# A change to a kernel

A Trainium2 kernel in raw Bass. Each change is traced through the code before it is run; then its result is given, and at the end why.

## The inputs

From the reference program:

~~~python
D_MODEL = 1024
BATCH = 1
SEQ = 512
DEPTH = 2
CHUNK = 64
MIX_WIDTH = D_MODEL
ATT_HEADS = 8
ATT_HEAD_DIM = 64
ATT_WIDTH = ATT_HEADS * ATT_HEAD_DIM
LEFT_CHUNKS = 8
BAND = (LEFT_CHUNKS + 1) * CHUNK
REL_CLIP = 256
RET_HEADS = 4
RET_HEAD_DIM = 128
RET_WIDTH = RET_HEADS * RET_HEAD_DIM
SPLIT_WIDTHS = (ATT_WIDTH, ATT_WIDTH, ATT_WIDTH, ATT_WIDTH,
                RET_WIDTH, RET_WIDTH, RET_WIDTH, RET_WIDTH)
IN_WIDTH = sum(SPLIT_WIDTHS)
EPS = 1e-6
ROPE_BASE = 10000.0
NEG_INF = -1e30
N_A = DEPTH // 2
N_B = DEPTH - N_A
N_HEADS = 16
HEAD_DIM = D_MODEL // N_HEADS
D_FF = 2816
CONV_WIDTH = 31
Q_BLOCK = 128
RMS_EPS = 1e-6
LN_EPS = 1e-5
HALF_STEP = 0.5
_drawn_inputs = setup_inputs
def setup_inputs(seed=0):
    out = dict(first_inputs(seed))
    for name, value in second_inputs(seed + 1).items():
        if name != "x":
            out[name + "_2"] = value
    return out
def setup_inputs(seed=0):
    import zlib
    import numpy as np
    out = dict(_drawn_inputs(seed))
    spreads = {}
    factors = {'rel_bias': 6.923,
     'ffn1_norm_2': 4.979,
     'mix_norm_2': 4.387,
     'ffn2_norm_2': 5.97,
     'conv_b_pw1_2': 26.036,
     'conv_b_dw_2': 20.044,
     'conv_ln_g_2': 16.39,
     'conv_ln_b_2': 32.674,
     'conv_b_pw2_2': 22.935,
     'kv_norm_2': 17.345,
     'final_norm_2': 8.742}
    for name, (base, spread) in spreads.items():
        noise = np.random.default_rng([zlib.crc32(name.encode()), seed]).standard_normal(out[name].shape)
        drawn = base * np.exp(spread * noise) if base else spread * noise
        out[name] = __import__('jax').numpy.asarray(drawn.astype(out[name].dtype))
    for name, factor in factors.items():
        out[name] = (out[name] * factor).astype(out[name].dtype)
    return out
~~~

## The kernel

This version passes the check below. Parts that the changes do not touch are left out, as marked.

~~~python
import math
import numpy as np
import concourse.bass as bass
from concourse import mybir
P = 128
DEPTH = 2
D_MODEL = 1024
SEQ = 512
KD = D_MODEL // P
ST = SEQ // P
ATT_HEADS, ATT_DIM = 8, 64
ATT_PAIRS = ATT_HEADS // 2
# ... lines 13 to 15 left out
SB_HEADS, SB_DIM = 16, 64
# ... lines 17 to 19 left out
KF_HALF = KF // 2
# ... lines 21 to 26 left out
CB = P // SHIFTS
# ... lines 28 to 36 left out
CHUNK = 16 * P
# ... lines 38 to 50 left out
class Tally:
    def __init__(self, sem):
        self.sem, self.count, self.offset = sem, 0, 0
    def inc(self, instruction, by=1):
        instruction.then_inc(self.sem, by)
        self.count += by
    def now(self):
        return self.count + self.offset
class Loop:
    def __init__(self, eng, start, end, per):
        self.eng, self.start, self.end, self.per = eng, start, end, per
    def __enter__(self):
        self.before = {t: t.count for t in self.per}
# ... lines 64 to 68 left out
    def __exit__(self, *error):
        if error[0] is None:
            for t, m in self.per.items():
                assert t.count - self.before[t] == m, (t.count - self.before[t], m)
                t.count, t.offset = self.before[t] + (self.end - self.start) * m, 0
        return self.fori.__exit__(*error)
ATT_UNITS = ATT_PAIRS * ST
RET_PRODUCTS = 8 * 2 * KD
LEAD, SHARE = 4, 7
def products_at(step):
    return min(LEAD + SHARE * step, RET_PRODUCTS)
def step_of(products):
# ... lines 81 to 86 stand in the diff
        order += [(f"att_in{l}", 6, 3), (f"att_v{l}", 2, 0), (f"ret_in{l}", 6, 3), (f"ret_v{l}", 2, 0),
                  (f"out{l}", 4, 0)]
# ... lines 89 to 95 stand in the diff
        c, u = c + chunks, u + used
    first["end"] = c
    return order, first, uses
def build(nc, x_t, positions, vecs_d, bias_d, decay_d, w_feat, w_tok, w_out, w_up, w_down, w_pw1, w_pw2,
          w_k, w_v, w_q, w_o, out_t):
    f32, f32r, i32 = mybir.dt.float32, mybir.dt.float32r, mybir.dt.int32
    ALU, ACT, AX = mybir.AluOpType, mybir.ActivationFunctionType, mybir.AxisListType
    order, first, uses = plan()
    def sb(name, shape, dt=f32):
        return nc.alloc_sbuf_tensor(name, shape, dt)
    raw = sb("raw", [P, 2, CHUNK])
# ... lines 107 to 115 stand in the diff
    sq_sum = sb("sq_sum", [P, SEQ])
    rms_b = sb("rms_b", [P, SEQ])
    ident = sb("ident", [P, P])
    ones = sb("ones", [P, P])
    upto = sb("upto", [P, P])
# ... lines 121 to 139 left out
    def region(name, word, shape, dt=f32):
        assert word + math.prod(shape[1:]) <= words, name
        return nc.alloc_sbuf_tensor_at(name, shape, dt, offset=base + 4 * word)
# ... lines 143 to 152 left out
    ret_qk = region("ret_qk", 16384, [P, 8, SEQ])
    ret_v = region("ret_v", 20480, [P, ST, SEQ])
    pos_raw = region("pos_raw", 20480, [P, SEQ], i32)
    ret_masked = [region("ret_masked0", 0, [P, ST, SEQ]), region("ret_masked1", 2048, [P, ST, SEQ])]
    y_hi = region("y_hi", 4096, [P, KD, SEQ], f32r)
    y_lo = region("y_lo", 8192, [P, KD, SEQ], f32r)
    gain_rms = tmp[:, 5, :]
    def prob(i, e):
        return tmp[:, 2 + 2 * (i % 2) + e, :]
    conv_in = region("conv_in", 0, [P, KD, CONV_COLS])
    conv_out = region("conv_out", 4352, [P, KD, SEQ])
    taps_diag = region("taps_diag", 8448, [P, len(CONV_ON_PE), TAP_GROUPS, SHIFTS, CB])
# ... lines 165 to 184 stand in the diff
    ps = nc.alloc_psum_tensor("ps", [P, 8, SEQ], f32)
    k_spill = nc.dram_tensor("k_spill", [P, KD, SEQ], f32).ap()
    v_spill = nc.dram_tensor("v_spill", [P, ST, D_MODEL], f32).ap()
    def semaphore(name):
        return nc.alloc_semaphore(name)
    raw_full = [semaphore("raw_full0"), semaphore("raw_full1")]
    hi_ready = semaphore("hi_ready")
    lo_ready = semaphore("lo_ready")
    chunk_done = semaphore("chunk_done")
    banks_free = [semaphore("banks_free0"), semaphore("banks_free1")]
# ... lines 195 to 201 left out
    x_updated = semaphore("x_updated")
    x_split = semaphore("x_split")
    y_split = semaphore("y_split")
# ... lines 205 to 216 left out
    staged = semaphore("staged")
    tile_done = semaphore("tile_done")
# ... lines 219 to 245 left out
    shifts_made = [semaphore(f"shifts_made{m}") for m in range(len(CONV_ON_PE))]
    conv_done = semaphore("conv_done")
    conv_moved = semaphore("conv_moved")
    ln_sums = semaphore("ln_sums")
    ln_root = semaphore("ln_root")
# ... lines 251 to 256 stand in the diff
    sb_soft = semaphore("sb_soft")
    sb_arg = semaphore("sb_arg")
    sb_rounded = semaphore("sb_rounded")
    sb_summed = semaphore("sb_summed")
    sb_exp = semaphore("sb_exp")
    sb_values = semaphore("sb_values")
    stored = semaphore("stored")
    dve_link = semaphore("dve_link")
    act_link = semaphore("act_link")
    pool_link = semaphore("pool_link")
    norm_no = {n: i for i, n in enumerate(
        ["att_in0", "att_in1", "final_gain", "up0", "pw1", "ln", "up1", "k", "q", "up3", "final"])}
    sum_no = {n: i - (i > norm_no["ln"]) for n, i in norm_no.items()}
    updates = {"att_in1": 0, "final_gain": 8, "pw1": 16, "up1": 24, "k": 32, "q": 40, "up3": 48, "final": 56}
    split_no = {n: i for i, n in enumerate(
        ["att_in0", "att_in1", "up0", "pw1", "up1", "k", "up2", "q", "up3"])}
    y_no = {n: i for i, n in enumerate(["out0", "out1", "pw2", "o"])}
    gates_before, g = {}, 0
    for name, n in [("att_in0", 4), ("ret_in0", 4), ("att_in1", 4), ("ret_in1", 4), ("up0", KF), ("pw1", KD),
                    ("up1", KF), ("up2", KF), ("up3", KF)]:
        gates_before[name], g = g, g + n
    hidden_before = {f"up{n}": KF * n for n in range(4)}
    v_no = {n: i for i, n in enumerate(["att_v0", "ret_v0", "att_v1", "ret_v1", "v0", "v1"])}
    norm_of = {"att_in0": "att_in0", "ret_in0": "att_in0", "att_in1": "att_in1", "ret_in1": "att_in1",
# ... lines 281 to 286 stand in the diff
    phase_chunks = {name: n for name, n, _ in order}
    block_cm = nc.Block()
    block = block_cm.__enter__()
    @block.sync
    def _(sp):
        def stream(name, source, start=0, end=None):
            c0, w = first[name], width(name)
            def pair(i):
                for s in range(2):
                    if c0 or not isinstance(i, int) or i:
                        sp.wait_ge(lo_ready, c0 + 2 * i + s - 1)
                    sp.dma_start(raw[:, s, 0:w], source[2 * i + s, :, :]).then_inc(raw_full[s], 16)
# ... lines 299 to 306 left out
        sp.dma_start(raw[:, 0, :], w_feat[0, 0, :, :]).then_inc(raw_full[0], 16)
# ... lines 308 to 310 left out
        sp.dma_start(raw[:, 1, :], w_feat[0, 1, :, :]).then_inc(raw_full[1], 16)
# ... lines 312 to 361 left out
        sp.wait_ge(banks_free[0], uses["k"] + 2)
        sp.wait_ge(banks_free[1], uses["k"] + 2)
        sp.dma_start(k_spill, sb_k[:, :, :]).then_inc(spilled, 16)
# ... lines 365 to 368 left out
        sp.wait_ge(chunk_done, first["q"])
        sp.dma_start(sb_k[:, :, :], k_spill).then_inc(refilled, 16)
        sp.dma_start(sb_v[:, :, :], v_spill).then_inc(refilled, 16)
# ... lines 372 to 375 left out
        for k in range(KD):
            sp.wait_ge(x_updated, updates["final"] + KD + k + 1)
# ... lines 378 to 380 left out
    def _(pool):
        link = Tally(pool_link)
        def low_pair(name, i):
            w = width(name)
            for s in range(2):
# ... lines 386 to 393 stand in the diff
                low_pair(name, 0)
        def triangle(tile, compare, fill):
            nc.gpsimd.affine_select(out=tile, in_=tile, pattern=[[-1, P]], compare_op=compare, fill=fill,
                                    base=0, channel_multiplier=1).then_inc(consts_made, 1)
        link.inc(nc.gpsimd.memset(ident[:, :], 0.0))
        link.inc(nc.gpsimd.memset(upto[:, :], 1.0))
        link.inc(nc.gpsimd.memset(ones[:, :], 1.0))
        pool.wait_ge(pool_link, link.now())
        triangle(ident[:, :], ALU.not_equal, 1.0)
        triangle(upto[:, :], ALU.is_ge, 0.0)
        for l in range(DEPTH):
# ... lines 405 to 409 left out
        for n in range(2):
            low_parts(f"up{n}")
            low_parts(f"down{n}")
            if n == 0:
                low_pair("pw1", 0)
                pool.wait_ge(chunk_done, first["pw1"])
# ... lines 416 to 423 left out
                pool.wait_ge(lo_ready, first["pw2"] + 2)
                low_pair("pw2", 1)
        low_parts("k")
        low_parts("v0")
# ... lines 428 to 461 stand in the diff
    def _(act):
        link = Tally(act_link)
        def high_part(name, i, s, ahead=0):
            c = first[name] + 2 * i + s
            w = width(name)
            act.wait_ge(raw_full[s], 16 * (first[name] // 2 + i + 1))
            if first[name] or not isinstance(i, int) or i:
                act.wait_ge(chunk_done, c - 1)
            nc.scalar.activation(w_hi[:, s, 0:w], raw[:, s, 0:w], ACT.Copy).then_inc(hi_ready, 1)
        def norm_root(name):
            root_of(name)
            row_of(name)
# ... lines 474 to 481 left out
        def row_of(name):
            act.wait_ge(rms_row_done, sum_no[name] + 1)
            nc.scalar.activation(rms_b[:, :], ps[:, 7, :], ACT.Copy).then_inc(rms_ready, 1)
        def layer(name, finish, norm=False, second_rounded=False):
            at = phase_names.index(name)
            following = phase_names[at + 1] if at + 1 < len(phase_names) else None
            pairs = phase_chunks[name] // 2
            def pair(i, last=False, first_pair=False):
                if not (first_pair and second_rounded):
                    high_part(name, i, 1)
                rounded_ahead = first_pair and name == "up0"
                if rounded_ahead:
                    high_part(name, i + 1, 0)
                if norm and first_pair:
                    norm_root(name)
                if not first_pair:
                    finish(i, 0)
                if rounded_ahead:
                    pass
                elif not last:
                    high_part(name, i + 1, 0)
                elif following:
                    high_part(following, 0, 0)
                if first_pair:
                    finish(i, 0)
                finish(i, 1)
            pair(0, last=pairs == 1, first_pair=True)
            if pairs > 3:
                with act.Fori(1, pairs - 1) as i:
                    pair(i)
            elif pairs == 3:
                pair(1)
            if pairs > 1:
                pair(pairs - 1, last=True)
        def nothing(i, s):
            pass
        def square(norm, j, slot, apart=0):
            act.wait_ge(x_updated, updates[norm] + j + 1)
            act.wait_ge(squares_summed, KD * sum_no[norm] + j - apart)
            nc.scalar.activation(tmp[:, slot, :], x[:, j, :], ACT.Square).then_inc(squares_ready, 1)
        def squares_of_two(norm):
            def finish(i, s):
                square(norm, 4 * i + 2 * s, 4, 1 if i or s else 0)
                square(norm, 4 * i + 2 * s + 1, 5, 1)
            return finish
# ... lines 527 to 545 left out
        def values_by_token(name, target, bank=4):
            def finish(i, s):
                if s == 0:
                    return
                act.wait_ge(chunk_done, first[name] + 2)
                for t in range(ST):
                    ins = nc.scalar.activation(target[:, t, :], ps[:, bank + t, :], ACT.Copy,
                                               scale=rms_t[:, t:t + 1])
                ins.then_inc(v_ready, 1)
# ... lines 555 to 565 left out
        for l in range(DEPTH):
# ... lines 567 to 578 left out
            def att_exp(i, e):
                at, n = 2 * (i % 2) + e, P * (i % ST + 1)
# ... lines 581 to 584 left out
            def att_move(i, e):
# ... lines 586 to 589 left out
                nc.scalar.activation(prob(i, e)[:, 0:n], ps[:, 6, 0:n], ACT.Copy).then_inc(probs_moved, 1)
# ... lines 591 to 614 left out
            if l == DEPTH - 1:
# ... lines 616 to 623 left out
                nc.scalar.activation(gain_rms, ps[:, 7, :], ACT.Copy).then_inc(rms_ready, 1)
# ... lines 625 to 644 left out
        for j in range(KD):
# ... lines 646 to 649 left out
            nc.scalar.activation(ln_y_hi[:, j, :], conv_out[:, j, :], ACT.Copy).then_inc(ln_hi, 1)
        layer("pw2", squares_of_two("up1"), second_rounded=True)
        feed_forward(1, "k")
        layer("k", nothing, norm=True)
        for half in range(2):
            layer(f"v{half}", values_by_token(f"v{half}", sb_v[:, :, SEQ * half:SEQ * (half + 1)], 4 * half))
# ... lines 656 to 669 stand in the diff
            nc.scalar.activation(t, t, ACT.Exp, scale=-1.0).then_inc(act_link, 1)
        def sb_logs(u):
# ... lines 672 to 688 stand in the diff
    def _(dve):
        link = Tally(dve_link)
        def then(instruction):
            link.inc(instruction)
            dve.wait_ge(dve_link, link.now())
        def split(j, gain, count):
            g = col(gain, j)
            then(nc.vector.tensor_scalar(x_hi[:, j, :], x[:, j, :], g, None, ALU.mult))
            nc.vector.scalar_tensor_tensor(out=x_lo[:, j, :], in0=x[:, j, :], scalar=g,
                                           in1=x_hi[:, j, :].bitcast(f32), op0=ALU.mult,
                                           op1=ALU.subtract).then_inc(count, 1)
# ... lines 700 to 718 left out
        def pairs_of(name, body, per=None, done=0, start=0):
            n = phase_chunks[name] // 2
            if n - start > 2:
                with Loop(dve, start, n, {link: per} if per else {}) as i:
                    body(i)
            else:
                for i in range(start, n):
                    body(i)
        def scaled(name, target, tile0=0, factor=None):
            def body(i):
                for s in range(2):
                    dve.wait_ge(chunk_done, first[name] + 2 * i + s + 1)
                    for t in range(2):
                        out, src = target[:, tile0 + 4 * i + 2 * s + t, :], ps[:, 2 * s + t, :]
                        if factor is None:
                            ins = nc.vector.tensor_tensor(out, src, rms_b[:, :], ALU.mult)
                        else:
                            ins = nc.vector.scalar_tensor_tensor(out=out, in0=src, scalar=factor,
                                                                 in1=rms_b[:, :], op0=ALU.mult, op1=ALU.mult)
                    ins.then_inc(banks_free[s], 1)
            return body
        def gate_arguments(name, i, base_gate):
            for s in range(2):
                dve.wait_ge(chunk_done, first[name] + 2 * i + s + 1)
                for t in range(2):
                    ins = nc.vector.tensor_tensor(gates[:, 2 * s + t, :], ps[:, 2 * s + t, :], rms_b[:, :], ALU.mult)
                    ins.then_inc(gate_in, 1)
                dve.wait_ge(gate_in, base_gate + 2 * s + 2)
                nc.vector.memset(scratch, 0.0).then_inc(banks_free[s], 1)
        def wait_rms(norm):
            dve.wait_ge(rms_ready, sum_no[norm] + 1)
        def update_two(name, norm, bias_name=None, split_gain=None, gain=None):
            clear_sum(norm)
            dve.wait_ge(x_split, KD * split_no["up0" if gain else norm])
            for c in range(4):
                dve.wait_ge(chunk_done, first[name] + c + 1)
                for t in range(2):
                    j = 2 * c + t
                    src = ps[:, 2 * (c % 2) + t, :]
                    if bias_name:
                        ins = nc.vector.scalar_tensor_tensor(out=x[:, j, :], in0=src, scalar=col(bias_name, j),
                                                             in1=x[:, j, :], op0=ALU.add, op1=ALU.add)
                    else:
                        ins = nc.vector.tensor_tensor(x[:, j, :], src, x[:, j, :], ALU.add)
                    ins.then_inc(x_updated, 1)
                for t in range(2):
                    j = 2 * c + t
                    dve.wait_ge(x_updated, updates[norm] + j + 1)
# ... lines 767 to 774 left out
            dve.wait_ge(x_updated, updates[norm] + KD)
        def feed_forward(n, norm, next_norm, next_split, next_gain):
# ... lines 777 to 783 left out
            def up_pair(i):
                for s in range(2):
                    j = 2 * i + s
                    dve.wait_ge(chunk_done, first[up] + j + 1)
# ... lines 788 to 790 left out
                    nc.vector.tensor_tensor(tmp[:, 2 + s, :], ps[:, 2 * s + 1, :], rms_b[:, :], ALU.mult)\
                        .then_inc(banks_free[s], 1)
# ... lines 793 to 798 left out
            if n == 0:
                up_pair(0)
                for j in range(KD):
                    ins = nc.vector.tensor_tensor(x[:, j, :], x[:, j, :], gain_rms, ALU.mult)
# ... lines 803 to 834 left out
        for l in range(DEPTH):
# ... lines 836 to 896 left out
            def ret_rotated(n):
# ... lines 898 to 903 left out
                src, a, b = ps[:, 2 * s + t, :], tmp[:, 0, :], tmp[:, 1, :]
# ... lines 905 to 941 left out
            for i in range(RET_HEADS // 2):
# ... lines 943 to 962 left out
                for s in range(2):
# ... lines 964 to 969 left out
                    nc.vector.memset(scratch, 0.0).then_inc(y_split, 1)
# ... lines 971 to 988 left out
        def gate(j):
            s = j % 2
            dve.wait_ge(chunk_done, first[name] + j + 1)
            nc.vector.tensor_tensor(tmp[:, s, :], ps[:, 2 * s + 1, :], rms_b[:, :], ALU.mult)\
                .then_inc(gate_in, 1)
            nc.vector.tensor_tensor(tmp[:, 2 + s, :], ps[:, 2 * s, :], rms_b[:, :], ALU.mult)\
                .then_inc(banks_free[s], 1)
        def gated(j):
            s = j % 2
            dve.wait_ge(banks_free[s], uses[name] + j // 2 + 1)
# ... lines 999 to 1007 left out
        def low(name, c):
            if (name, c) == ("pw1", 2):
                dve.wait_ge(lo_ready, first["pw1"] + 2)
            dve.wait_ge(hi_ready, first[name] + c + 1)
            nc.vector.tensor_tensor(w_lo[:, c % 2, :], raw[:, c % 2, :], w_hi[:, c % 2, :].bitcast(f32),
                                    ALU.subtract).then_inc(lo_ready, 1)
        gated_at, sum_at = {}, [0, 0]
        def tap_of(j, tap):
            w = vecs[:, bass.ds(w_dw + CONV_WIDTH * j + tap, 1)]
            src, acc = conv_in[:, j, tap:tap + SEQ], [conv_out[:, j, :], tmp[:, 4, :]][tap % 2]
# ... lines 1018 to 1029 left out
            if tap == CONV_WIDTH - 1:
                dve.wait_ge(dve_link, link.now())
# ... lines 1032 to 1059 left out
        for j in range(KD):
            dve.wait_ge(ln_hi, j + 1)
            nc.vector.tensor_tensor(ln_y_lo[:, j, :], conv_out[:, j, :], ln_y_hi[:, j, :].bitcast(f32),
                                    ALU.subtract).then_inc(y_split, 1)
# ... lines 1064 to 1067 left out
        pairs_of("k", scaled("k", sb_k))
        dve.wait_ge(x_split, KD * split_no["up2"])
        for half in range(2):
            dve.wait_ge(chunk_done, first["v1"] + half + 1)
            for j in range(KD // 2 * half, KD // 2 * (half + 1)):
                split(j, "ffn1_norm1", x_split)
# ... lines 1074 to 1081 stand in the diff
            if u >= 6:
                dve.wait_ge(sb_soft, u - 5)
            nc.vector.tensor_scalar(tmp[:, u % 6, 0:n].bitcast(i32), ps[:, Z_BANK[u % 6], 0:n].bitcast(i32),
                                    0x7FFFFFFF, None, ALU.bitwise_and).then_inc(sb_abs, 1)
        def sb_softplus(u):
            n = SPAN[u % 8 // 2]
            dve.wait_ge(sb_log, u + 1)
            nc.vector.scalar_tensor_tensor(out=tmp[:, u % 6, 0:n], in0=ps[:, Z_BANK[u % 6], 0:n], scalar=0.0,
                                           in1=tmp[:, u % 6, 0:n], op0=ALU.max, op1=ALU.add)\
                .then_inc(sb_summed, 1)
        def sb_rounds(u):
# ... lines 1093 to 1097 left out
            nc.vector.tensor_copy(soft_hi[:, soft_span(u)], tmp[:, u % 6, 0:n]).then_inc(sb_rounded, 1)
        slots = SB_HEADS * ST // 2
        for i in range(slots + 3):
            if 1 <= i <= slots:
                sb_softplus(2 * (i - 1))
                sb_rounds(2 * (i - 1))
            if i < slots:
                sb_absolute(2 * i)
                sb_absolute(2 * i + 1)
# ... lines 1107 to 1119 stand in the diff
        feed_forward(3, "up3", "final", None, None)
        invert_root("final")
        wait_rms("final")
        for j in range(KD):
            nc.vector.scalar_tensor_tensor(out=x[:, j, :], in0=x[:, j, :], scalar=col("final_norm", j),
                                           in1=rms_b[:, :], op0=ALU.mult, op1=ALU.mult).then_inc(x_updated, 1)
    @block.tensor
    def _(pe):
        def product(out, hi, lo, src_hi, src_lo, start, stop):
            nc.tensor.matmul(out, hi, src_hi, start=start, stop=False, skip_group_check=True)
            nc.tensor.matmul(out, hi, src_lo, start=False, stop=False, skip_group_check=True)
            return nc.tensor.matmul(out, lo, src_hi, start=False, stop=stop, skip_group_check=True)
        def sum_over_features(source, bank, first_col, done):
            for c in range(ST):
                ins = nc.tensor.matmul(ps[:, bank, first_col + c:first_col + c + 1],
                                       source[:, P * c:P * (c + 1)], ones[:, 0:1], start=True, stop=True)
            ins.then_inc(done, 1)
        def rows_of(by_token, bank, done):
            for c in range(ST):
                ins = nc.tensor.matmul(ps[:, bank, P * c:P * (c + 1)],
                                       by_token[:, c:c + 1].to_broadcast([P, P]), ident[:, :],
                                       start=True, stop=True)
            ins.then_inc(done, 1)
        def norm_sums(norm):
            pe.wait_ge(squares_summed, KD * (sum_no[norm] + 1))
            sum_over_features(sq_sum, 6, 0, sums_done)
        def norm_rows(norm):
# ... lines 1147 to 1152 stand in the diff
                    pe.wait_ge(split_count, split_base + k + 1)
# ... lines 1154 to 1160 stand in the diff
                    between[k]()
        def layer(name, norm=None, split_name=None, after_pair=None):
            def sums():
                norm_sums(norm)
            def rows():
                norm_rows(norm)
            fitted = [{}, {}]
            if norm == "att_in0":
                fitted = [{KD - 1: sums}, {2: rows}]
            elif norm == "up0":
                fitted = [{3: lambda: norm_sums("final_gain"), 6: lambda: norm_rows("final_gain")},
                          {4: sums, KD - 1: rows}]
            elif norm:
                fitted = [{KD - 2: sums}, {0: rows}]
            updated = updates.get("final_gain" if norm == "up0" else norm)
            two_a_chunk = norm in ("att_in1", "up0", "up1", "up3")
            def pair(i, first_pair=False):
                for s in range(2):
                    if not isinstance(uses[name] + i, int) or uses[name] + i:
                        pe.wait_ge(banks_free[s], uses[name] + i)
                    if first_pair and updated is not None:
                        pe.wait_ge(x_updated, updated + KD - (1 - s) * (2 if two_a_chunk else 1))
                    if first_pair and s == 0 and split_name:
                        two_tiles(name, i, s, x_split, KD * split_no[split_name], fitted[0])
                    elif first_pair and s:
                        two_tiles(name, i, s, between=fitted[1])
                    else:
                        two_tiles(name, i, s)
            pair(0, True)
            n = phase_chunks[name] // 2
            if n > 3 and after_pair is None:
                with pe.Fori(1, n) as i:
                    pair(i)
            else:
                for i in range(1, n):
                    pair(i)
                    if after_pair:
                        after_pair(i)
        def values_layer(name, bank=4, freed=None):
            for half in range(2):
                pe.wait_ge(lo_ready, first[name] + half + 1)
                for kk in range(KD // 2):
                    k, at = KD // 2 * half + kk, SEQ * kk
                    for t in range(ST):
                        if freed is not None and k == 0 and t % 2 == 0:
                            pe.wait_ge(banks_free[t // 2], freed)
                        tok = slice(P * t, P * (t + 1))
                        ins = product(ps[:, bank + t, :], x_hi[:, k, tok], x_lo[:, k, tok],
                                      w_hi[:, half, at:at + SEQ], w_lo[:, half, at:at + SEQ],
                                      k == 0, k == KD - 1)
                ins.then_inc(chunk_done, 1)
        def out_layer(name, next_norm, source=(x_hi, x_lo)):
            for c in range(4):
                if c < 2:
                    pe.wait_ge(banks_free[c], uses[name])
                else:
                    pe.wait_ge(x_updated, updates[next_norm] + 2 * (c - 1))
# ... lines 1218 to 1221 left out
        def down_layer(n, next_norm):
            name = f"down{n}"
            hidden = hidden_before[f"up{n}"]
            def tiles(i, first_pair=False):
                for s in range(2):
                    if first_pair:
                        pe.wait_ge(banks_free[s], uses[name])
                    else:
                        pe.wait_ge(x_updated, updates[next_norm] + 2 * i + s - 1)
                    for half in range(2):
                        pe.wait_ge(lo_ready, first[name] + 4 * i + 2 * s + half + 1)
                        if first_pair and s == 0:
                            pe.wait_ge(hidden_ready, hidden + KF_HALF * (half + 1))
                        for kk in range(KF_HALF):
                            k, at = KF_HALF * half + kk, P * kk
                            ins = product(ps[:, 2 * s, :], w_hi[:, half, at:at + P], w_lo[:, half, at:at + P],
                                          hid_hi[:, k, :], hid_lo[:, k, :], k == 0, k == KF - 1)
                        ins.then_inc(chunk_done, 1)
# ... lines 1240 to 1243 left out
        for l in range(DEPTH):
# ... lines 1245 to 1248 left out
            def ret_products(start, end):
                for n in range(start, end):
                    if n < 12 * KD:
                        name = f"ret_in{l}"
                        c, t, k = n // (2 * KD), n // KD % 2, n % KD
                        s, at = c % 2, KD * P * t + P * k
                        if n % (2 * KD) == 0:
                            pe.wait_ge(banks_free[s], uses[name] + c // 2)
                            pe.wait_ge(lo_ready, first[name] + c + 1)
                        ins = product(ps[:, 2 * s + t, :], w_hi[:, s, at:at + P], w_lo[:, s, at:at + P],
                                      x_hi[:, k, :], x_lo[:, k, :], k == 0, k == KD - 1)
                        if k == KD - 1:
                            ins.then_inc(chunk_done if t else tile_done, 1)
                    else:
                        name = f"ret_v{l}"
                        half, kk, t = n // (2 * KD) - 6, n // ST % ST, n % ST
                        k, at, tok = ST * half + kk, SEQ * kk, slice(P * t, P * (t + 1))
# ... lines 1266 to 1270 left out
                        ins = product(ps[:, t, :], x_hi[:, k, tok], x_lo[:, k, tok],
# ... lines 1272 to 1274 left out
            def att_scores(i):
# ... lines 1276 to 1282 left out
                for e in range(2):
                    rows = slice(ATT_DIM * e, ATT_DIM * (e + 1))
                    ins = nc.tensor.matmul(ps[:, 4 + e, 0:n], qk[rows, pair, P * qt:P * (qt + 1)],
                                           qk[rows, ATT_PAIRS + pair, 0:n], start=True, stop=True)
                ins.then_inc(scores_done, 1)
            def att_transposes(i, e):
# ... lines 1289 to 1291 left out
                for kt in range(i % ST + 1):
                    ins = nc.tensor.transpose(ps[:, 6, P * kt:P * (kt + 1)], score[:, i % 2, e, P * kt:P * (kt + 1)],
                                              ident[:, :])
                ins.then_inc(transposed, 1)
            def att_values(i):
# ... lines 1297 to 1300 left out
                for kt in range(qt + 1):
                    for e in range(2):
                        rows, at = slice(ATT_DIM * e, ATT_DIM * (e + 1)), P * pair + ATT_DIM * e
                        ins = nc.tensor.matmul(ps[rows, 7, P * qt:P * (qt + 1)], v_tok[:, kt, at:at + ATT_DIM],
                                               prob(i, e)[:, P * kt:P * (kt + 1)], start=kt == 0, stop=kt == qt,
                                               skip_group_check=True)
                ins.then_inc(values_done, 1)
# ... lines 1308 to 1323 left out
            for i in range(RET_HEADS // 2):
                h0 = RET_HEADS * l + 2 * i
                pe.wait_ge(y_split, KD * y_no[f"out{l}"] + 4 * i)
                def scores(s, kt):
                    if 4 * s + kt >= 2:
                        pe.wait_ge(masked_ready, ST * h0 + 4 * s + kt - 1)
# ... lines 1330 to 1332 left out
                def values(s):
                    pe.wait_ge(masked_ready, ST * (h0 + s + 1))
                    for kt in range(ST):
                        ins = nc.tensor.matmul(ps[:, 4 + s, P * kt:SEQ], ret_v[:, kt, P * (2 * i + s):P * (2 * i + s + 1)],
                                               ret_masked[s][:, kt, P * kt:SEQ], start=kt == 0, stop=kt == ST - 1,
                                               skip_group_check=True)
                    ins.then_inc(ret_values, 1)
# ... lines 1340 to 1356 left out
        def tile_taps(m):
# ... lines 1358 to 1361 left out
            for g in range(TAP_GROUPS):
                for b in range(SHIFTS):
                    ins = nc.tensor.matmul(ps[CB * b:CB * (b + 1), 4 + m % 2, :], taps_diag[:, m, g, b, :],
                                           shifted[:, m % SHIFT_RING, b, SHIFTS * g:SHIFTS * g + SEQ],
                                           start=g == 0, stop=g == TAP_GROUPS - 1, skip_group_check=True)
            ins.then_inc(conv_done, 1)
# ... lines 1368 to 1388 left out
        layer("up1", "up1", "up1")
        down_layer(1, "k")
        layer("k", "k", "k")
        pe.wait_ge(rms_ready, sum_no["k"] + 1)
        values_layer("v0", 0, uses["k"] + 2)
        values_layer("v1")
        pe.wait_ge(v_ready, v_no["v0"] + 1)
# ... lines 1396 to 1405 stand in the diff
            keys = slice(P * kt, P * (kt + 1))
            if r == 0:
                pe.wait_ge(staged, 2 * (pair + 1))
            if i >= 3:
                pe.wait_ge(sb_exp, 2 * (i - 3) + 2)
            for k_part, q_part in ((sb_qk_hi, sb_qk_hi), (sb_qk_hi, sb_qk_lo), (sb_qk_lo, sb_qk_hi)):
                for e in range(2):
                    rows = slice(SB_DIM * e, SB_DIM * (e + 1))
                    nc.tensor.matmul(ps[:, Z_BANK[(2 * i + e) % 6], 0:n], k_part[rows, st, 1, keys],
                                     q_part[rows, st, 0, P * kt:SEQ], start=k_part is q_part, stop=False,
# ... lines 1416 to 1419 left out
        def sb_arguments(u):
            pair, r, e = u // 8, u % 8 // 2, u % 2
            pe.wait_ge(sb_soft, u + 1)
            for later in range(r + 1):
                weights = neg_upto if later == r else neg_ones
                at = soft_span(8 * pair + 2 * later + e)
                for part in (soft_hi, soft_lo):
                    ins = nc.tensor.matmul(ps[:, Z_BANK[u % 6], P * (r - later):SPAN[r]], weights[:, :],
                                           part[:, at], start=False, stop=later == r and part is soft_lo,
                                           skip_group_check=True)
            ins.then_inc(sb_arg, 1)
        def sb_sums(u):
# ... lines 1432 to 1444 stand in the diff
                sb_arguments(2 * (i - 2))
                sb_arguments(2 * (i - 2) + 1)
            if i >= 3:
                sb_sums(2 * (i - 3))
                sb_sums(2 * (i - 3) + 1)
        out_layer("o", "up3", (o_hi, o_lo))
        layer("up3", "up3", "up3")
        down_layer(3, "final")
        norm_sums("final")
        norm_rows("final")
    block_cm.__exit__(None, None, None)
def kernel(**inputs):
# ... lines 1457 to 1482 left out
    def columns(v):
# ... lines 1484 to 1526 left out
~~~

## The check

Each version is built for the chip and then run in the instruction-level simulator with its race detector on. The run must end, and the outputs must be finite and agree with the reference within bounds. A version can fail by a data race, a semaphore race, a deadlock, NaN or inf, wrong values, a read of memory that it has not written, or a refusal by the build. The simulator fills memory that was never written with NaN and refuses most reads of bytes that still belong to an earlier tile. The race detector takes semaphore waits and drains, with what follows from them, as order. Queue order serves between TensorE's matmuls and transposes, except in the row-tile case below; on another engine it does not order a compute instruction's write after an earlier compute instruction's read, whatever the distance. It also counts as data races, when nothing orders them, two engines on one PSUM bank and 32-partition quadrant, reads included; two matmuls from different row tiles of one tiling mode into one bank and quadrant; and two Pool instructions in which different Q7 cores both read or both write the same 16 partitions, the cores being counted from each operand's start partition. A wait on an engine's compute instruction covers its earlier compute instructions. Most reads of SBUF or PSUM bytes last written under another tensor's name are refused, padding included.

## Change 1, to the kernel above

~~~diff
--- before.py
+++ after.py
@@ -81,6 +81,10 @@
     return max(0, -(-(products - LEAD - 3) // SHARE))
 def step_after(products):
     return max(0, -(-(products - LEAD) // SHARE))
+Q_SLOTS = 5 * KD // 2
+PIECES = 4
+SB_HIGHS = {4: 0, 6: 1, 8: 2, 10: 3, 13: 4, 15: 5, 17: 6, 19: 7, 21: 8, 23: 9, 25: 10, 27: 11}
+SB_LOWS = {i + 1: n for i, n in SB_HIGHS.items()}
 def plan():
     order = []
     for l in range(DEPTH):
@@ -89,7 +93,7 @@
     def ffn(n):
         return [(f"up{n}", KF, KF // 2), (f"down{n}", 2 * KD, 0)]
     order += ffn(0) + [("pw1", 8, 4), ("pw2", 4, 0)] + ffn(1) + [("k", 4, 2), ("v0", 2, 0), ("v1", 2, 0)]
-    order += ffn(2) + [("q", 4, 2), ("o", 4, 0)] + ffn(3)
+    order += ffn(2) + [("q", 4, 0), ("o", 4, 0)] + ffn(3)
     first, uses, c, u = {}, {}, 0, 0
     for name, chunks, used in order:
         first[name], uses[name] = c, u
@@ -107,9 +111,7 @@
     w_hi = sb("w_hi", [P, 2, CHUNK], f32r)
     w_lo = sb("w_lo", [P, 2, CHUNK], f32r)
     x = sb("x", [P, KD, SEQ])
-    hi_at = nc.sbuf_base
     x_hi = sb("x_hi", [P, KD, SEQ], f32r)
-    lo_at = nc.sbuf_base
     x_lo = sb("x_lo", [P, KD, SEQ], f32r)
     vecs = sb("vecs", [P, N_VECS])
     tmp = sb("tmp", [P, 6, SEQ])
@@ -165,20 +167,21 @@
     shifted = region("shifted", 13568, [P, SHIFT_RING, SHIFTS, SHIFTED])
     ln_y_hi = region("ln_y_hi", 0, [P, KD, SEQ], f32r)
     ln_y_lo = region("ln_y_lo", 12544, [P, KD, SEQ], f32r)
-    sb_q = region("sb_q", 0, [P, KD, SEQ])
-    sb_k = region("sb_k", 4096, [P, KD, SEQ])
-    sb_v = region("sb_v", 8192, [P, ST, D_MODEL])
-    sb_qk_hi = region("sb_qk_hi", 12288, [P, 2, 2, SEQ], f32r)
-    sb_qk_lo = region("sb_qk_lo", 14336, [P, 2, 2, SEQ], f32r)
-    stick = region("stick", 16384, [P, 6, SEQ])
+    sb_k = region("sb_k", 0, [P, KD, SEQ])
+    sb_v = region("sb_v", 4096, [P, ST, D_MODEL])
+    sb_qk_hi = region("sb_qk_hi", 8192, [P, 2, 2, SEQ], f32r)
+    sb_qk_lo = region("sb_qk_lo", 10240, [P, 2, 2, SEQ], f32r)
+    sb_q = region("sb_q", 12288, [P, 3, SEQ])
+    soft_hi = region("soft_hi", 13824, [P, 3328], f32r)
+    soft_lo = region("soft_lo", 17152, [P, 3328], f32r)
+    stick = region("stick", 20480, [P, 4, SEQ])
     o_hi = region("o_hi", 0, [P, KD, SEQ], f32r)
-    o_lo = region("o_lo", 4096, [P, KD, SEQ], f32r)
+    o_lo = region("o_lo", 4096, [P, ST, D_MODEL], f32r)
     Z_BANK = [0, 1, 2, 3, 6, 7]
+    VALUE_BANK = [4, 4, 4, 4, 4, 5, 4, 5]
     SPAN = [P * (r + 1) for r in range(ST)]
     SOFT_AT = [[[0, 128], [256, 512], [1536, 1920], [2304, 2816]],
                [[768, 896], [1024, 1280], [1536, 1920], [2304, 2816]]]
-    soft_hi = nc.alloc_sbuf_tensor_at("soft_hi", [P, 3328], f32r, offset=hi_at)
-    soft_lo = nc.alloc_sbuf_tensor_at("soft_lo", [P, 3328], f32r, offset=lo_at)
     def soft_span(u):
         pair, r, e = u // 8, u % 8 // 2, u % 2
         return slice(SOFT_AT[pair % 2][r][e], SOFT_AT[pair % 2][r][e] + SPAN[r])
@@ -251,6 +254,9 @@
     ln_hi = semaphore("ln_hi")
     spilled = semaphore("spilled")
     refilled = semaphore("refilled")
+    sb_q_ready = semaphore("sb_q_ready")
+    sb_high_pieces = semaphore("sb_high_pieces")
+    sb_low_pieces = semaphore("sb_low_pieces")
     sb_z = semaphore("sb_z")
     sb_abs = semaphore("sb_abs")
     sb_log = semaphore("sb_log")
@@ -281,6 +287,10 @@
                "up0": "up0", "pw1": "pw1", "up1": "up1", "k": "k", "v": "k", "up2": "k", "q": "q", "up3": "up3"}
     def col(name, j=0):
         return vecs[:, bass.ds(VCOL[name] + j, 1)]
+    def sb_piece(n):
+        name, c = (("q", 3), ("o", 0), ("o", 1))[n // PIECES]
+        at = CHUNK // PIECES * (n % PIECES)
+        return first[name] + c, c % 2, slice(at, at + CHUNK // PIECES), n % PIECES == PIECES - 1
     def width(name):
         return DOWN_CHUNK if name.startswith("down") else CHUNK
     phase_names = [name for name, _, _ in order]
@@ -386,8 +396,11 @@
                 pool.wait_ge(hi_ready, first[name] + 2 * i + s + 1)
                 nc.gpsimd.tensor_tensor(w_lo[:, s, 0:w], raw[:, s, 0:w], w_hi[:, s, 0:w].bitcast(f32),
                                         ALU.subtract).then_inc(lo_ready, 1)
-        def low_parts(name):
-            if phase_chunks[name] > 2:
+        def low_parts(name, start=0):
+            if start:
+                for i in range(start, phase_chunks[name] // 2):
+                    low_pair(name, i)
+            elif phase_chunks[name] > 2:
                 with pool.Fori(0, phase_chunks[name] // 2) as i:
                     low_pair(name, i)
             else:
@@ -428,34 +441,33 @@
         low_parts("v1")
         low_parts("up2")
         low_parts("down2")
-        low_parts("q")
+        low_pair("q", 0)
         def stage_sb(pair, part):
-            s, k, source = pair % 2, part % 2, (sb_q, sb_k)[part % 2]
+            s, k, source = pair % 2, part % 2, (sb_q[:, pair % 3, :], sb_k[:, pair, :])[part % 2]
+            if part == 0:
+                pool.wait_ge(sb_q_ready, pair + 1)
             if part == 0 and pair >= 2:
                 pool.wait_ge(sb_z, 8 * (pair - 1))
             if part < 2:
-                link.inc(nc.gpsimd.tensor_copy(sb_qk_hi[:, s, k, :], source[:, pair, :]))
+                link.inc(nc.gpsimd.tensor_copy(sb_qk_hi[:, s, k, :], source))
             else:
                 pool.wait_ge(pool_link, link.now())
-                nc.gpsimd.tensor_tensor(sb_qk_lo[:, s, k, :], source[:, pair, :],
+                nc.gpsimd.tensor_tensor(sb_qk_lo[:, s, k, :], source,
                                         sb_qk_hi[:, s, k, :].bitcast(f32), ALU.subtract).then_inc(staged, 1)
         def soft_low(u):
             pool.wait_ge(sb_rounded, u + 1)
             nc.gpsimd.tensor_tensor(soft_lo[:, soft_span(u)], tmp[:, u % 6, 0:SPAN[u % 8 // 2]],
                                     soft_hi[:, soft_span(u)].bitcast(f32), ALU.subtract).then_inc(sb_soft, 1)
-        pool.wait_ge(banks_free[0], uses["q"] + 1)
         pool.wait_ge(refilled, 32)
         for part in range(4):
             stage_sb(0, part)
         for part in range(4):
             stage_sb(1, part)
-        for s in range(2):
-            pool.wait_ge(banks_free[s], uses["q"] + 2)
         for u in range(SB_HEADS * ST):
             soft_low(u)
             if u % 8 < 4 and 2 <= u // 8 + 1 < SB_PAIRS:
                 stage_sb(u // 8 + 1, u % 8)
-        low_parts("o")
+        low_parts("o", 1)
         low_parts("up3")
         low_parts("down3")
     @block.scalar
@@ -656,14 +668,16 @@
         act.wait_ge(v_ready, v_no["v1"] + 1)
         act.dma_start(v_spill, sb_v[:, :, :]).then_inc(spilled, 16)
         feed_forward(2, "q")
-        layer("q", nothing, norm=True)
+        high_part("q", 0, 1)
+        norm_root("q")
+        high_part("q", 1, 0)
         nc.scalar.preload_act_table_set("natural_log_exp_and_others")
         def sb_weights(u):
             n = SPAN[u % 8 // 2]
             act.wait_ge(sb_arg, u + 1)
-            if u >= 6:
-                act.wait_ge(sb_values, u - 5)
-            nc.scalar.activation(stick[:, u % 6, 0:n], ps[:, Z_BANK[u % 6], 0:n], ACT.Exp).then_inc(sb_exp, 1)
+            if u >= 4:
+                act.wait_ge(sb_values, u - 3)
+            nc.scalar.activation(stick[:, u % 4, 0:n], ps[:, Z_BANK[u % 6], 0:n], ACT.Exp).then_inc(sb_exp, 1)
         def sb_decay(u):
             t = tmp[:, u % 6, 0:SPAN[u % 8 // 2]]
             act.wait_ge(sb_abs, u + 1)
@@ -672,17 +686,26 @@
             t = tmp[:, u % 6, 0:SPAN[u % 8 // 2]]
             act.wait_ge(act_link, u + 1)
             nc.scalar.activation(t, t, ACT.Ln, bias=1.0).then_inc(sb_log, 1)
+        def sb_high(n):
+            c, s, columns, last = sb_piece(n)
+            if n % PIECES == 0:
+                act.wait_ge(raw_full[s], 16 * (c // 2 + 1))
+                act.wait_ge(chunk_done, c - 1)
+            nc.scalar.activation(w_hi[:, s, columns], raw[:, s, columns], ACT.Copy)\
+                .then_inc(hi_ready if last else sb_high_pieces, 1)
         slots = SB_HEADS * ST // 2
         for i in range(slots + 2):
             if i < slots:
                 sb_decay(2 * i)
                 sb_decay(2 * i + 1)
+            if i in SB_HIGHS:
+                sb_high(SB_HIGHS[i])
             for e in range(2):
                 if i >= 2:
                     sb_weights(2 * (i - 2) + e)
                 if i < slots:
                     sb_logs(2 * i + e)
-        layer("o", squares_of_two("up3"))
+        layer("o", squares_of_two("up3"), second_rounded=True)
         feed_forward(3, "final")
         norm_root("final")
     @block.vector
@@ -1074,8 +1097,30 @@
         feed_forward(2, "k", "q", "q", "mix_norm1")
         invert_root("q")
         wait_rms("q")
-        pairs_of("q", scaled("q", sb_q, factor=SB_DIM ** -0.5))
-        dve.wait_ge(chunk_done, first["o"])
+        def sb_query(t):
+            if t < 2:
+                dve.wait_ge(chunk_done, first["q"] + 1)
+            elif t % 2:
+                dve.wait_ge(chunk_done, first["q"] + t // 2 + 1)
+            else:
+                dve.wait_ge(tile_done, 6 * DEPTH + t // 2)
+            if t >= 3:
+                dve.wait_ge(staged, 2 * (t - 2))
+            nc.vector.scalar_tensor_tensor(out=sb_q[:, t % 3, :], in0=ps[:, t if t < 2 else 5, :],
+                                           scalar=SB_DIM ** -0.5, in1=rms_b[:, :], op0=ALU.mult,
+                                           op1=ALU.mult).then_inc(sb_q_ready, 1)
+        def sb_low(n):
+            c, s, columns, last = sb_piece(n)
+            if last:
+                dve.wait_ge(hi_ready, c + 1)
+            else:
+                dve.wait_ge(sb_high_pieces, n - n // PIECES + 1)
+            nc.vector.tensor_tensor(w_lo[:, s, columns], raw[:, s, columns], w_hi[:, s, columns].bitcast(f32),
+                                    ALU.subtract).then_inc(lo_ready if last else sb_low_pieces, 1)
+        sb_query(0)
+        sb_query(1)
+        low("q", 2)
+        sb_query(2)
         def sb_absolute(u):
             n = SPAN[u % 8 // 2]
             dve.wait_ge(sb_z, u + 1)
@@ -1107,13 +1152,19 @@
             if 1 <= i <= slots:
                 sb_softplus(2 * (i - 1) + 1)
                 sb_rounds(2 * (i - 1) + 1)
+            if i in SB_LOWS:
+                sb_low(SB_LOWS[i])
+            if i % 4 == 3 and i < Q_SLOTS:
+                sb_query(3 + i // 4)
             if i >= 6 and i % 4 == 2:
                 pair = (i - 6) // 4
-                src = ps[:, 4 + pair % 2, :]
+                src = ps[:, VALUE_BANK[pair], :]
                 dve.wait_ge(sb_values, 8 * (pair + 1))
                 dve.wait_ge(staged, 2 * (pair + 1))
                 then(nc.vector.tensor_copy(o_hi[:, pair, :], src))
-                then(nc.vector.tensor_tensor(o_lo[:, pair, :], src, o_hi[:, pair, :].bitcast(f32),
+                by_token = "p (t n) -> p t n"
+                then(nc.vector.tensor_tensor(o_lo[:, :, P * pair:P * (pair + 1)], src.rearrange(by_token, t=ST),
+                                             o_hi[:, pair, :].bitcast(f32).rearrange(by_token, t=ST),
                                              ALU.subtract))
                 nc.vector.memset(scratch, 0.0).then_inc(y_split, 1)
         update_two("o", "up3", split_gain="ffn2_norm1")
@@ -1147,6 +1198,9 @@
             pe.wait_ge(rms_t_ready, sum_no[norm] + 1)
             rows_of(rms_t, 7, rms_row_done)
         def two_tiles(name, i, s, split_count=None, split_base=0, between={}, source=(x_hi, x_lo)):
+            hi_of, lo_of = (lambda k: source[0][:, k, :]), (lambda k: source[1][:, k, :])
+            if source[1] is o_lo:
+                lo_of = lambda k: o_lo[:, :, P * k:P * (k + 1)]
             pe.wait_ge(lo_ready, first[name] + 2 * i + s + 1)
             for k in range(KD):
                 if split_count is not None:
@@ -1154,7 +1208,7 @@
                 for t in range(2):
                     at = (KD * t + k) * P
                     ins = product(ps[:, 2 * s + t, :], w_hi[:, s, at:at + P], w_lo[:, s, at:at + P],
-                                  source[0][:, k, :], source[1][:, k, :], k == 0, k == KD - 1)
+                                  hi_of(k), lo_of(k), k == 0, k == KD - 1)
                 if k == KD - 1:
                     ins.then_inc(chunk_done, 1)
                 if k in between:
@@ -1396,10 +1450,26 @@
         layer("up2", None, "up2")
         down_layer(2, "q")
         pe.wait_ge(v_ready, v_no["v1"] + 1)
-        layer("q", "q", "q")
+        pe.wait_ge(banks_free[0], uses["q"])
+        pe.wait_ge(x_updated, updates["q"] + KD - 1)
+        two_tiles("q", 0, 0, x_split, KD * split_no["q"],
+                  {KD - 2: lambda: norm_sums("q"), KD - 1: lambda: norm_rows("q")})
+        def query_products(start, end):
+            for n in range(start, end):
+                c, t, k = 1 + n // (2 * KD), n // KD % 2, n % KD
+                s, at = c % 2, (KD * t + k) * P
+                if n % (2 * KD) == 0:
+                    pe.wait_ge(lo_ready, first["q"] + c + 1)
+                if k == 0 and n:
+                    pe.wait_ge(sb_q_ready, 2 + n // KD)
+                ins = product(ps[:, 5, :], w_hi[:, s, at:at + P], w_lo[:, s, at:at + P], x_hi[:, k, :],
+                              x_lo[:, k, :], k == 0, k == KD - 1)
+                if k == KD - 1:
+                    ins.then_inc(chunk_done if t else tile_done, 1)
+        query_products(0, KD)
         pe.wait_ge(rms_ready, sum_no["q"] + 1)
-        for s in range(2):
-            pe.wait_ge(banks_free[s], uses["q"] + 2)
+        pe.wait_ge(x_updated, updates["q"] + KD)
+        pe.wait_ge(sb_q_ready, 2)
         def sb_scores(i):
             pair, r = i // 4, i % 4
             kt, st, n = ST - 1 - r, pair % 2, SPAN[r]
@@ -1432,13 +1502,17 @@
             pair, r, e = u // 8, u % 8 // 2, u % 2
             kt, rows = ST - 1 - r, slice(SB_DIM * e, SB_DIM * (e + 1))
             pe.wait_ge(sb_exp, u + 1)
-            if u % 8 == 0 and pair >= 2:
-                pe.wait_ge(y_split, KD * y_no["o"] + pair - 1)
-            nc.tensor.matmul(ps[rows, 4 + pair % 2, P * kt:SEQ], sb_v[:, kt, SB_DIM * (u // 8 * 2 + e):SB_DIM * (u // 8 * 2 + e + 1)],
-                             stick[:, u % 6, 0:SPAN[r]], start=r == 0, stop=r == ST - 1,
+            if u % 8 == 0 and VALUE_BANK[pair] in VALUE_BANK[:pair]:
+                pe.wait_ge(y_split, KD * y_no["o"] + max(p for p in range(pair) if VALUE_BANK[p] == VALUE_BANK[pair]) + 1)
+            if u % 8 == 0 and VALUE_BANK[pair] == 5:
+                pe.wait_ge(sb_q_ready, KD)
+            nc.tensor.matmul(ps[rows, VALUE_BANK[pair], P * kt:SEQ], sb_v[:, kt, SB_DIM * (u // 8 * 2 + e):SB_DIM * (u // 8 * 2 + e + 1)],
+                             stick[:, u % 4, 0:SPAN[r]], start=r == 0, stop=r == ST - 1,
                              skip_group_check=True).then_inc(sb_values, 1)
         slots = SB_HEADS * ST // 2
         for i in range(slots + 3):
+            if i < Q_SLOTS:
+                query_products(KD + 2 * i, KD + 2 * i + 2)
             if i < slots:
                 sb_scores(i)
             if 2 <= i < slots + 2:
~~~

### Trace

1. The diff, hunk by hunk.
 - Constants: `Q_SLOTS = 20`, `PIECES = 4`, and the slot maps `SB_HIGHS`/`SB_LOWS`.
 - `plan`: "q" now uses 0 bank pairs.
 - SBUF: `sb_k` to word 0, `sb_v` to 4096, `sb_qk_*` to 8192/10240, `sb_q` a ring of 3 at 12288, `soft_*` at 13824/17152, `stick` with 4 slots at 20480, `o_lo` by token at 4096.
 - PSUM: `VALUE_BANK`, with bank 5 shared with the query products.
 - Semaphores: `sb_q_ready`, `sb_high_pieces`, `sb_low_pieces`, and the helper `sb_piece`.
 - Pool: `low_parts("q")` becomes `low_pair("q", 0)`; `stage_sb` waits `sb_q_ready`; the two `banks_free` waits go; "o" starts at pair 1.
 - Scalar: q chunks 0 to 2 are rounded whole; q chunk 3 and o chunks 0 and 1 in pieces; `stick` goes to `u % 4`.
 - Vector: `sb_query`, `sb_low`, `low("q", 2)`; the token-wise `o_lo` write.
 - Tensor: `two_tiles` reads `o_lo` by token; `query_products` is spread over slots; new bank waits in `sb_sums`.

2. Space. `stick` ends at 20480 + 4·512 = 22528, the same word where `ret_v` (20480 + 4·512) ends in the passing code. `soft_lo` ends at 17152 + 3328 = 20480. `sb_q` spans 12288 to 13824. The new attention regions do not overlap each other, and the end is already proven legal.

3. Does `o_lo` over `sb_v` destroy values still needed? Pair p writes `o_lo[:, :, P*p:P*(p+1)]`, the same bytes as `sb_v` columns of heads 2p and 2p+1. Vector first waits `sb_values, 8 * (pair + 1)`, so those columns have had their last read. `o_hi[:, p, :]` covers `sb_k[:, p, :]`, and `staged, 2 * (pair + 1)` covers its staging. Closed by those two waits.

4. Does the `sb_q` ring lose a pair? For t = 3 the wait is `staged` ≥ 2, pair 0 wholly staged; for t = 7 it is ≥ 10, pair 4. Each matches slot t − 3. Pool's read of pair t waits `sb_q_ready` ≥ t + 1. Closed.

5. Bank 5 by hand. `query_products(0, 8)` is tile 2. Slot i issues products 8+2i and 9+2i, so tile 3 ends in slot 3, where Vector runs `sb_query(3)`. Product 16 (slot 4) waits `sb_q_ready` ≥ 4, meaning tile 3 was read. Slot 19 ends with product 47, tile 7, and `sb_query(7)` is in slot 19. Pair 5's first value product is in slot 23 and waits `sb_q_ready` ≥ 8. Pair 7 waits for pair 5's `y_split`; pair 6 waits for pair 4's. These orders close without a cycle.

6. Pieces. For n = 4 Vector waits `sb_high_pieces` ≥ 4 − 1 + 1 = 4; three non-last pieces precede it, so the count is right. q chunk 3 is finished by Vector in slot 11, and Tensor first needs it at product 32, n = 8 + 24, slot 12. Scalar's slot-4 wait is `chunk_done` ≥ first + 2, given by Tensor in slot 3. No deadlock there.

7. `lo_ready` now has two incrementing engines inside phase q. Let F be `first["q"]`. Pool makes chunks 0 and 1 in `low_pair("q", 0)`, raising the count to F + 1 and F + 2. Vector makes chunk 2 by `low("q", 2)`, meant to raise it to F + 3. Can Vector's increment come before Pool's for chunk 1?
 - `low` waits `hi_ready, first[name] + c + 1`, that is F + 3. Its extra wait `dve.wait_ge(lo_ready, first["pw1"] + 2)` applies only when `(name, c) == ("pw1", 2)`, so it is skipped for q.
 - Scalar's rounding of chunk 2, `high_part("q", 1, 0)`, waits `raw_full[0]` and `chunk_done` ≥ F + 1, chunk 0 only.
 - The raw DMA of chunk 2 waits `lo_ready, c0 + 2 * i + s - 1` = F + 1, again chunk 0.
 - Tensor's chunk 0 in `two_tiles` waits `lo_ready` ≥ F + 1. The two norm calls in `between` come before `query_products(0, KD)`, whose `lo_ready` ≥ F + 2 is Tensor's first wait touching chunk 1.

8. Could Vector inherit the order elsewhere? Before `low("q", 2)` it runs `wait_rms("q")`, `sb_query(0)` and `sb_query(1)`. The first depends on Scalar's row copy after Tensor's `norm_rows`, all before Tensor's F + 2 wait. Both queries wait only `chunk_done` ≥ F + 1. `sb_query(2)`, which would follow chunk 1's products, comes after `low`. No printed wait on this path carries Pool's second q increment to Vector.

9. Consequence. With Pool slow on chunk 1, chunk 0's increment plus Vector's chunk-2 increment make F + 2. Tensor's wait for chunk 1, `pe.wait_ge(lo_ready, first["q"] + c + 1)`, is then met while `w_lo[:, 1, :]` is unfinished. The sync queue's wait for chunk 3, also F + 2, can be met likewise and overwrite `raw[:, 1]` under Pool's read. The Trainium skill's overview says engines run in parallel and synchronize only through semaphores, so Pool being likely earlier is no order. Different increments can meet one wait, although the usual timing gives Pool the lead and right values.

10. The other handoffs. Vector's chunk 3 comes after its own chunk 2, and Scalar's slot-4 wait on chunk 1's products brings in Pool's increment. Back to Pool at o chunk 2: its high part needs o chunk 0 finished, and Tensor reaches that only after `y_split` increments that follow `sb_low` in slot 28. That handoff is ordered.

11. Weighing. The ring, bank, alias and piece counts close. The q chunk 1 to chunk 2 handoff on `lo_ready` stays open on the printed lines, independently of run timing. A data race is its possible companion, but with usual timing the unordered increments are met first. The forecast is a semaphore race.

Verdict before the run: it fails with a semaphore race (chance of passing: 7 in 100).

### Result

The version failed with a semaphore race.

~~~text
SemaphoreRace: DVE (I-5092) increments semaphore 103:lo_ready from 176 to 177 and is not ordered after SP (I-599)'s wait for it >= 176, which can be met by Pool (I-979) (incremented it to 176) and also by this update: on hardware the wait may pass after either.
~~~

## Trying a fix

Steps 7 to 9 found this. DVE's 176 to 177 is `low("q", 2)`; Pool's 176 is q chunk 1; SP's wait for 176 is chunk 3's F + 2, with F = 174. The repair must order Vector's increment after Pool's, as `low` already does for pw1.

~~~diff
--- before.py
+++ after.py
@@ -1030,6 +1030,6 @@
                 gated_at[j] = link.now()
         def low(name, c):
-            if (name, c) == ("pw1", 2):
-                dve.wait_ge(lo_ready, first["pw1"] + 2)
+            if (name, c) in (("pw1", 2), ("q", 2)):
+                dve.wait_ge(lo_ready, first[name] + 2)
             dve.wait_ge(hi_ready, first[name] + c + 1)
             nc.vector.tensor_tensor(w_lo[:, c % 2, :], raw[:, c % 2, :], w_hi[:, c % 2, :].bitcast(f32),
~~~

Vector now increments `lo_ready` for q chunk 2 only after Pool's two q increments, so the waits of SP and Tensor for F + 2 count increments that precede Vector's. Pool's `low_pair("q", 0)` needs only Scalar's first two q roundings, so no cycle appears. Chunk 3 and the first o chunks follow on Vector, and Pool returns after Tensor's o chunk 0. The remaining risk is a second fault in the later slots, which the first run never reached. Chance of passing: 84 in 100.

The patched version passed the check.

The pass confirms that Vector's increment needed Pool's second q increment before it. The wait in `low` cures the fault and gives up only the freedom to make chunk 2's low part while Pool is on chunk 1. F = 174 rests on `KF`, a left-out line. The patched version was not run on a chip.

## Why change 1 failed

An increment that a wait did not count is safe when it is ordered after the wait, or after the increments that the wait counted. Vector's had neither order. The message states the danger, that the wait may pass after either. In the passing kernel Pool made all of q's low parts by `low_parts("q")`.

On a chip the early pass would let the DMA overwrite `raw[:, 1]` under Pool's read, or Tensor read unfinished `w_lo[:, 1, :]`. Harm is possible, though usual timing may avoid it; not run.

The trace in hindsight. The forecast was right. Step 7 decided it, and steps 8 and 9 followed it to SP's wait for chunk 3. The result settles the doubt that Pool's usual lead might count as order: it does not.

Step 10 holds for chunk 3, though not through Tensor's wait for chunk 1, which step 9 shows can be met without Pool's second increment. Tensor ends chunk 1's products in slot 3, after `sb_scores(0)` has waited `pe.wait_ge(staged, 2 * (pair + 1))` in slot 0, and Pool stages only after `low_pair("q", 0)`. Scalar's slot-4 wait therefore does bring in Pool's increment.

Its conclusion about Pool's return at o chunk 2 also holds on printed lines: before `low_parts("o", 1)`, `soft_low(63)` waits `sb_rounded` ≥ 64, which Vector reaches in slot 32, after its last piece in slot 28. The patched version adds no wait there and passed.

To carry over. When part of one phase's increments of a shared semaphore moves to another engine, check each wait that the new engine's increment could meet. Where the wait does not count it, that increment must be ordered after the wait, or after the increments that the wait counted; an order after data that depends only on an increment before the last counted one, here chunk 0's, is not enough.
